# A change to a kernel

A Trainium2 kernel in raw Bass. Each change is traced through the code before it is run; then its result is given, and at the end why.

## The inputs

From the reference program:

~~~python
D_MODEL = 1024
BATCH = 1
SEQ = 128
DEPTH = 1
DEC_BATCH = 1
DEC_SEQ = 256
PAST_LEN = 128
GRID_W = 64
EPS = 1e-6
GLA_HEADS = 4
GLA_DK = 64
GLA_DV = 128
GLA_GATE_RANK = 16
GLA_GATE_NORM = 16.0
GLA_CHUNK = 32
GLA_KEY_W = GLA_HEADS * GLA_DK
GLA_VAL_W = GLA_HEADS * GLA_DV
MLA_HEADS = 4
Q_LORA = 256
KV_LORA = 128
NOPE_DIM = 64
ROPE_DIM = 32
V_DIM = 128
QK_DIM = NOPE_DIM + ROPE_DIM
MLA_OUT_W = MLA_HEADS * V_DIM
ROPE_THETA = 10000.0
ATTN_BLOCK = 128
MIX_W = GLA_VAL_W + MLA_OUT_W
IN_WIDTHS = (GLA_KEY_W, GLA_KEY_W, GLA_VAL_W, GLA_VAL_W, GLA_GATE_RANK, GLA_GATE_RANK, Q_LORA, KV_LORA, ROPE_DIM)
D_IN = sum(IN_WIDTHS)
N_EXPERTS = 64
TOP_K = 8
N_GROUPS = 8
TOPK_GROUPS = 4
D_EXPERT = 256
ROUTED_SCALE = 2.5
MOE_BLOCK = 128
kernel_name = 'hybrid_gla_mla_moe_diffusion_step'
~~~

The reference program's inputs, by name, type and shape:

~~~text
x_prompt: float32 [1, 128, 1024]
x_sample: float32 [1, 256, 1024]
c: float32 [1, 1024]
state_gla_fwd: float32 [1, 1, 4, 64, 128]
state_gla_bwd: float32 [1, 1, 4, 64, 128]
cache_mla_ckv: float32 [1, 1, 128, 128]
cache_mla_krope: float32 [1, 1, 128, 32]
c_ctx: float32 [1024]
w_ada: float32 [1, 1024, 6144]
b_ada: float32 [1, 6144]
g_norm1: float32 [1, 1024]
g_norm2: float32 [1, 1024]
w_in: float32 [1, 1024, 1984]
w_gk_fwd: float32 [1, 16, 256]
b_gk_fwd: float32 [1, 256]
w_gk_bwd: float32 [1, 16, 256]
b_gk_bwd: float32 [1, 256]
g_gla_out: float32 [1, 128]
g_q_lora: float32 [1, 256]
w_uq: float32 [1, 256, 384]
g_kv_lora: float32 [1, 128]
w_ukv: float32 [1, 128, 768]
g_qk_q: float32 [1, 96]
g_qk_k: float32 [1, 96]
w_out: float32 [1, 1024, 1024]
w_router: float32 [1, 1024, 64]
b_router: float32 [1, 64]
w_exp_gate: float32 [1, 64, 1024, 256]
w_exp_up: float32 [1, 64, 1024, 256]
w_exp_down: float32 [1, 64, 256, 1024]
w_sh_gate: float32 [1, 1024, 256]
w_sh_up: float32 [1, 1024, 256]
w_sh_down: float32 [1, 256, 1024]
~~~

## The kernel

This version passes the check below. Parts that the changes do not touch are left out, as marked.

~~~python
from contextlib import ExitStack
import numpy as np
import concourse.bass as bass
from concourse import mybir
F32 = mybir.dt.float32
F32R = mybir.dt.float32r
BF16 = mybir.dt.bfloat16
I32 = mybir.dt.int32
ALU = mybir.AluOpType
ACT = mybir.ActivationFunctionType
AX = mybir.AxisListType
P = 128
D = 1024
NC = D // P
NT = 3
TOK = NT * P
# ... lines 17 to 21 left out
NE, NG, TOPG, TOPK, DE = 64, 8, 4, 8, 256
# ... lines 23 to 26 left out
SLOT = 64
QTR = 32
QPU = P // QTR
PAIR = 2 * P
WIDE = 13
PINNED = (0, 1)
FREE = NE - len(PINNED)
NMAIN = NE // 2
NOVER = 56
NUNIT = NMAIN + NOVER // 2
UNITS = NUNIT + 2
NJOB = NE + NOVER
QMAIN, QOVER = NMAIN * QPU, 2 * NOVER
GCOL = 2 * QPU + 2
def shape_constants():
    i = np.arange(P)
    ident = np.eye(P, dtype=np.float32)
    before = (i[:, None] <= i[None, :]).astype(np.float32)
    after = (i[:, None] >= i[None, :]).astype(np.float32)
    strict = (i[:, None] < i[None, :]).astype(np.float32)
    half = ROPE // 4
# ... lines 48 to 56 left out
    earlier = np.broadcast_to((np.arange(NG)[None, :] < np.arange(NG)[:, None]).reshape(1, NG * NG), (P, NG * NG))
    over = np.broadcast_to(np.arange(NOVER).astype(np.float32), (P, NOVER))
    percol = np.arange(P)[:, None]
    last = 2 * NE * TOK
# ... lines 61 to 63 left out
    slots = np.where(np.isin(i, PINNED), SLOT + QTR, SLOT)[:, None]
    unit, quarter = np.arange(NMAIN)[:, None], np.arange(QPU)[None, :]
    wide = (unit > 0) & (unit <= WIDE)
    first = quarter < np.where(wide, 3, 2)
# ... lines 68 to 70 left out
    turned = np.array([0, 2, 1, 0])[None, :]
    within = np.where(wide, turned, quarter % 2).reshape(1, -1)
    qoff = np.broadcast_to(QTR * np.concatenate([within, (np.arange(QOVER) % 2)[None]], 1), (P, QMAIN + QOVER))
    step = np.broadcast_to(SLOT * np.arange(TOK // SLOT), (P, TOK // SLOT))
    four = np.broadcast_to(4 * np.arange(NOVER // 4), (P, NOVER // 4))
    token = np.broadcast_to((TOK - np.arange(TOK)).astype(np.float32), (P, TOK))
    mine = (i[:, None] // QTR == (np.arange(2 * QPU) % QPU)[None, :]).astype(np.float32)
    number = TOK - i[:, None] - P * np.arange(NT)[None, :]
# ... lines 79 to 103 left out
def build(nc, A, O):
    ctx = ExitStack()
    with ctx:
        base = (nc.sbuf_base + 63) // 64 * 64
        def at(name, off, shape, dt=F32):
            return nc.alloc_sbuf_tensor_at(name, shape, dt, offset=base + int(off * KB))
        def sem(name):
            return ctx.enter_context(nc.semaphore(name))
# ... lines 112 to 160 left out
        ident, strict, ones = (keep[:, k * P:(k + 1) * P] for k in range(3))
        slotrow = keep[:, 3 * P:3 * P + PAIR]
# ... lines 163 to 205 left out
        ps = ctx.enter_context(nc.psum_tensor("ps", [P, 8, 512], F32))
# ... lines 207 to 212 left out
        S = {n: sem(n) for n in names}
# ... lines 214 to 224 left out
        xg = at("xg", 10, [P, 2, D])
        slot_row = at("slot_row", 18, [P, 2], I32)
# ... lines 227 to 234 left out
        posq = at("posq", 5.5, [P, NT, UNITS * QPU])
        jobs = at("jobs", 9.5, [1, NJOB + 2], I32)
        gmov = at("gmov", 182, [P, NT, UNITS, GCOL], F32R)
# ... lines 238 to 242 left out
        raw_dn[1].append([w[:] for w in split_dn])
        yhigh = at("yhigh", 124, [P, 2, D], F32R)
        ylow = at("ylow", 132, [P, 2, D], F32R)
        xs = at("xs", 62, [P, NC, PAIR])
        ys = at("ys", 70, [P, 2, D], F32R)
# ... lines 248 to 256 stand in the diff
            o += CW[n][1]
        def lc(n):
            return late[:, LCW[n][0]:LCW[n][0] + LCW[n][1]]
        token, mine, number = lc("token"), lc("mine"), lc("number")
        gt2 = at("gt2", 22, [P, 2, D])
        h2_dram = nc.dram_tensor("h2_spill", [TOK, D], F32, kind="Internal").ap()
# ... lines 263 to 274 left out
        score, select, weight, picked = (rtile(NT, NE) for _ in range(4))
# ... lines 276 to 280 left out
        posp = rtile(NT, NE)
        ncol = rtile(2)
        rank, wide, narrow, cap, excess, ntile, base, end, pcount = (rtile(1) for _ in range(9))
        kcmp, ownm = rtile(NE), rtile(QMAIN)
        cmpc = rtile(TOK // SLOT)
        owner, owner2, offs = rtile(NOVER), rtile(NOVER), rtile(NOVER)
        poT, gaT = rtile(NT, P), rtile(NT, P)
        pcmp = rtile(NOVER // 4)
        slots = sm(4)
        gtok, gslot = slots[:, 0:2], slots[:, 2:4]
        next_slots = sm(4)
        gtmp = sm(2, 2 * QPU)
        maskb = rtb[:, 0:3 * NE].rearrange("p (t e) -> p t e", e=NE)
        strictb, onesb = rtb[:, 3 * NE:3 * NE + P], rtb[:, 3 * NE + P:3 * NE + 2 * P]
        slotsb, countb = rtb[:, 3 * NE + 2 * P:4 * NE + 2 * P], rtb[:, 4 * NE + 2 * P:]
        ss3, v3, r3, t3 = sm(NT), sm(NT), sm(NT), sm(NT)
        ssa, va = sm(1), sm(1)
# ... lines 298 to 304 stand in the diff
        gu_in = [sem(f"gu_in{k}") for k in range(2)]
        dn_in = [sem(f"dn_in{k}") for k in range(2)]
        block = ctx.enter_context(nc.Block())
        lat = [(0, 0), (1, 1), (1, 2)]
# ... lines 309 to 317 left out
        freed_no, freed_all = {}, 0
# ... lines 319 to 324 left out
        wo = [f"wo{t}{n}" for t in range(NT) for n in range(2)] + [f"sg{t}" for t in range(NT)]
        wo_no = {n: k for k, n in enumerate(wo)}
        hr = [f"{n}{t}{x}" for t in range(NT) for n, x in (("h", 0), ("h", 1), ("r", ""))] \
            + [f"sa{t}" for t in range(NT)] + [f"sd{t}{n}" for t in range(NT) for n in range(2)]
        hr_no = {n: k for k, n in enumerate(hr)}
        NADA = 16
        def mbank(n, w=512):
            return ps[:, 5 + misc_no[n] % 3, 0:w]
        def pbank(n, w=512):
            return ps[:, proj_no[n] % 4, 0:w]
# ... lines 335 to 341 stand in the diff
        last_order = [(n, t) for n in range(2) for t in (1, 2, 0)]
        last_bank = (4, 5, 6, 7, 0, 3)
        scale_order = [(n, s) for n in range(2) for s in (1, 0)]
        @block.sync
        def _(sp):
# ... lines 347 to 412 left out
            sp.wait_ge(S["misc_done"], misc_no["pv2"] + 1)
            sp.dma_start(x1[:, 1:3, :], A["x_sample"][0].rearrange("(t p) d -> p t d", p=P)).then_inc(S["x1_in"], 16)
            sp.wait_ge(S["misc_done"], misc_no["o2"] + 1)
# ... lines 416 to 419 left out
            def load_gu(half, experts, js=(0, 1)):
                for j in js:
                    e = experts[j]
                    sp.dma_start(raw_gu[half][j][:, 0], gate_of(e)).then_inc(gu_in[half], 16)
                    sp.dma_start(raw_gu[half][j][:, 1], up_of(e)).then_inc(gu_in[half], 16)
            def load_dn(half, experts):
                for j, e in enumerate(experts):
                    if half and j:
                        for f in range(2):
                            sp.dma_start(split_dn[f][:], down_of(e)[:, f]).then_inc(dn_in[half], 8 * 2)
                    else:
                        sp.dma_start(whole_dn[half][j][:], down_of(e)).then_inc(dn_in[half], 16)
# ... lines 432 to 437 left out
            def experts_of(unit, js=(0, 1)):
                return [sp.value_load(jobs[0:1, bass.ds(unit * 2 + j, 1)] if not isinstance(unit, int)
                                      else jobs[0:1, unit * 2 + j:unit * 2 + j + 1], min_val=0, max_val=NE - 1) for j in js]
            sp.dma_start(w_shgu[:, 0], rows_pc(A["w_sh_gate"][0], DE)).then_inc(S["shgu_in"], 16)
            sp.dma_start(w_shgu[:, 1], rows_pc(A["w_sh_up"][0], DE)).then_inc(S["shgu_in"], 16)
            sp.dma_start(late[:], A["c_late"]).then_inc(S["late_in"], 16)
            sp.dma_start(whole_dn[0][0][:], down_of(PINNED[0])).then_inc(dn_in[0], 16)
            for t in range(NT):
                if t == 2:
                    sp.wait_ge(S["wo_done"], wo_no["wo21"] + 1)
                    load_gu(0, PINNED)
                    sp.dma_start(whole_dn[0][1][:], down_of(PINNED[1])).then_inc(dn_in[0], 16)
                sp.wait_ge(S["h2_ready"], t + 1)
                sp.dma_start(h2_dram[t * P:(t + 1) * P], h2[:, t]).then_inc(S["h2_out"], 16)
            sp.dma_start(w_shd[:], A["w_sh_down"][0].rearrange("(p c) n -> p c n", c=2)).then_inc(S["shd_in"], 16)
            sp.wait_ge(S["jobs_ready"], 1)
            second = experts_of(1, (0,))
            load_gu(1, second, (0,))
            second += experts_of(1, (1,))
            load_dn(1, second)
# ... lines 458 to 466 stand in the diff
                    sp.wait_ge(S["up_done"], u + 1)
                    load_gu(half, experts)
                    sp.wait_ge(S["y_done"], 2 * u + 4)
                    load_dn(half, experts)
# ... lines 471 to 477 left out
        def _(pe):
            def mm(out, l, r, first, last):
                return nc.tensor.matmul(out, l, r, start=first, stop=last)
            def open_misc(n):
                k = misc_no[n]
                if k >= 3:
                    if misc[k - 3] in act_misc:
                        pe.wait_ge(S["misc_act"], act_misc.index(misc[k - 3]) + 1)
                    else:
                        pe.wait_ge(S["misc_sb"], freed_no[misc[k - 3]])
                return mbank(n)
# ... lines 489 to 559 left out
            first, second = range(NC // 2), range(NC // 2, NC)
# ... lines 561 to 771 left out
            def shared_up(t, cs=range(NC)):
                if cs[0] == 0:
                    pe.wait_ge(S["shgu_in"], 32)
                    pe.wait_ge(S["wo_sb"], wo_no[f"sg{t}"] - 2)
                o = wbank(f"sg{t}")
                for c in cs:
                    last = mm(o, h2T[:, c, t * P:(t + 1) * P], w_shgu[:, :, c, :], c == 0, c == NC - 1)
                if cs[-1] == NC - 1:
                    last.then_inc(S["wo_done"], 1)
            def shared_turn(t):
                pe.wait_ge(S["sh_a_ready"], t + 1)
                o = open_hr(f"sa{t}")
                for f in range(2):
                    last = nc.tensor.transpose(o[:, f * P:(f + 1) * P], sh_a[t][:, f::2], ident)
                last.then_inc(S["hr_done"], 1)
            def shared_down(t):
                pe.wait_ge(S["shd_in"], 16)
                pe.wait_ge(S["hr_sb"], hr_no[f"sa{t}"] + 1)
                for n in range(2):
                    o = open_hr(f"sd{t}{n}")
                    for f in range(2):
                        last = mm(o, sh_aT[t][:, f, :], w_shd[:, f, n * 512:(n + 1) * 512], f == 0, f == 1)
                    last.then_inc(S["hr_done"], 1)
# ... lines 795 to 817 left out
            out_half(2, 1, range(2, NC))
            shared_up(0, range(6))
            h2_t(2)
            shared_up(0, range(6, NC))
# ... lines 822 to 828 stand in the diff
                last.then_inc(S["gates_done"], 1)
            pe.wait_ge(S["mask_ready"], 1)
            pe.wait_ge(S["late_in"], 16)
            o = open_misc("pos")
# ... lines 833 to 835 left out
            last.then_inc(S["misc_done"], 1)
# ... lines 837 to 842 left out
            mm(o[0:NE, NE:NE + 2], lc("minus")[0:1], ident[0:1, 0:2], False, True).then_inc(S["misc_done"], 1)
# ... lines 844 to 846 left out
            mm(o[0:1, 0:NE].rearrange("p (u j) -> p u j", j=2), lc("percol")[0:NE],
               ownm[0:NE].rearrange("e (u q) -> e u q", q=QPU)[:, :, 0::QPU - 1], True, True).then_inc(S["misc_done"], 1)
            pe.wait_ge(S["misc_sb"], freed_no["pos"])
            for n, z in (("tabP", posp), ("tabG", weight)):
                o = open_misc(n)
                if n == "tabG":
                    pe.wait_ge(S["weight_ready"], NT)
# ... lines 854 to 861 stand in the diff
                for t in range(NT):
                    last = mm(o[:, t * QMAIN:(t + 1) * QMAIN], z[0:NE, t, :], ownm[0:NE], True, True)
                last.then_inc(S["misc_done"], 1)
            pe.wait_ge(S["cnt_sb"], 1)
            o = open_misc("start")
# ... lines 867 to 895 stand in the diff
            def up(p, half, wide):
                u = 2 * p + half
                pe.wait_ge(gu_in[half], 64 * p + 64)
                pe.wait_ge(S["gated"], u + 1)
                for c in range(NC):
                    if c == 0:
                        pe.wait_ge(S["xs_act"], 2 * p + half + 1)
                    if c == 4:
                        pe.wait_ge(S["xs_dve"], 2 * p + half + 1)
                    for a, b, j in columns(wide):
                        last = mm(ps[a:b, 0, :], xs[:, c, half * P + a:half * P + b], raw_gu[half][j][:, :, c, :], c == 0, c == NC - 1)
                last.then_inc(S["up_done"], 1)
            def turn(p, half, more):
                u = 2 * p + half
                pe.wait_ge(S["gated"], u + 2)
                pe.wait_ge(S["ast_ready"], u + 1)
                if half == 1:
                    pe.wait_ge(S["next_ready"], p + 2 if more else p + 1)
                for f in range(2):
                    last = nc.tensor.transpose(ps[:, 3, f * P:(f + 1) * P], act_a[:, f::2], ident)
                last.then_inc(S["turned"], 1)
            def down(p, half, wide):
# ... lines 918 to 921 left out
                pe.wait_ge(S["yl_done"], 2 * u + 2)
                for n in range(2):
# ... lines 924 to 926 left out
                    last.then_inc(S["y_done"], 1)
            def scatter(p, half, ks):
                i = 2 * p + half
                pe.wait_ge(S["place_ready"], i + 1)
                pe.wait_ge(S["yl_done"], 2 * i + 2)
                for k in ks:
                    if half or k > 3:
                        pe.wait_ge(S["acc_done"], 6 * i + k - 3)
                    elif k == 2:
                        pe.wait_ge(S["xs_act"], 2 * p + 2)
                    elif k == 3:
                        pe.wait_ge(S["xs_dve"], 2 * p + 2)
                    t, n = k // 2, k % 2
                    for z in range(2):
                        last = mm(ps[:, 4 + (6 * half + k) % 4, :], place[:, 1 - half, t * P:(t + 1) * P],
                                  ys[:, z, n * 512:(n + 1) * 512], z == 0, z == 1)
                    last.then_inc(S["scat_done"], 1)
            def scaled(k, unit, opens):
                n, t = last_order[k]
                h = slice(n * 512, (n + 1) * 512)
                if opens:
# ... lines 948 to 967 stand in the diff
            gate_slots(2)
            pe.wait_ge(S["hr_sb"], len(hr))
            down(0, 0, False)
            up(0, 1, True)
            scatter(0, 1, range(3))
            turn(0, 1, True)
            scatter(0, 1, range(3, 6))
            for half in range(2):
                pe.wait_ge(xg_in[half], 32)
                for n in range(2):
                    pe.wait_ge(S["acc_done"], 9 + 2 * half + n)
# ... lines 979 to 981 left out
            n_pairs = pe.value_load(jobs[0:1, NJOB:NJOB + 1], min_val=NMAIN // 2, max_val=NUNIT // 2)
            final = pe.value_load(jobs[0:1, NJOB + 1:NJOB + 2], min_val=NMAIN // 2 - 1, max_val=NUNIT // 2 - 1)
            def pair(p, wide, more=True):
# ... lines 985 to 988 left out
                if more:
                    pe.wait_ge(S["pick_ready"], p + 2)
# ... lines 991 to 997 left out
                if more:
                    for half in range(2):
                        pe.wait_ge(xg_in[half], 16 * p + 32)
                        for n in range(2):
                            pe.wait_ge(S["acc_done"], 12 * p + 9 + 2 * half + n)
# ... lines 1003 to 1030 left out
        def _(act):
            chain = [0]
            def own(i):
                chain[0] += 1
                i.then_inc(S["act_chain"], 1)
                act.wait_ge(S["act_chain"], chain[0])
# ... lines 1037 to 1131 left out
            def h2_take(t):
                for n in range(1 if t == 2 else 2):
                    act.wait_ge(S["hr_done"], hr_no[f"h{t}{n}"] + 1)
                    nc.scalar.copy(h2T[:, 4 * n:4 * n + 4, t * P:(t + 1) * P],
                                   hbank(f"h{t}{n}").rearrange("p (c j) -> p c j", c=4)).then_inc(S["hr_sb"], 1)
            def scores_take(t):
                act.wait_ge(S["hr_done"], hr_no[f"r{t}"] + 1)
                nc.scalar.activation(score[:, t, :], hbank(f"r{t}", NE), ACT.Exp, scale=-1.0).then_inc(S["score_ready"], 1)
                act.wait_ge(S["score_ready"], t + 1)
                act.sem_inc(S["hr_sb"], 1)
            def shared_silu(t):
                if t:
                    act.wait_ge(S["sh_a_ready"], t)
                act.wait_ge(S["wo_done"], wo_no[f"sg{t}"] + 1)
                nc.scalar.activation(sh_sil[:], wbank(f"sg{t}")[:, 0:DE], ACT.Silu).then_inc(S["sh_sil_ready"], 1)
            def shared_turned(t):
                act.wait_ge(S["hr_done"], hr_no[f"sa{t}"] + 1)
                nc.scalar.copy(sh_aT[t][:].rearrange("p f j -> p (f j)"), hbank(f"sa{t}", 2 * P)).then_inc(S["hr_sb"], 1)
            def shared_out(t):
                act.wait_ge(S["h2_out"], 16 * NT)
                for n in range(2):
                    act.wait_ge(S["hr_done"], hr_no[f"sd{t}{n}"] + 1)
                    nc.scalar.copy(acc[:, t, n * 512:(n + 1) * 512], hbank(f"sd{t}{n}")).then_inc(S["hr_sb"], 1)
# ... lines 1155 to 1162 left out
            act.wait_ge(S["hr_sb"], hr_no["h20"] + 1)
            act.wait_ge(S["h21_taken"], 1)
            act.sem_inc(S["hr_sb"], 1)
            scores_take(2)
            shared_silu(0)
            shared_silu(1)
# ... lines 1169 to 1176 stand in the diff
                act.wait_ge(S["gated"], u + 1)
                nc.scalar.activation(sil[:], ps[:, 0, 0:DE], ACT.Silu).then_inc(S["silu_done"], 1)
            def take_turned(p, half):
                u = 2 * p + half
                act.wait_ge(S["turned"], u + 2)
                act.wait_ge(S["y_done"], 2 * u + 2)
                nc.scalar.copy(ast[:].rearrange("p f s -> p (f s)"), ps[:, 3, 0:2 * P]).then_inc(S["ast_ready"], 1)
            def high_y(p, half):
                u = 2 * p + half
                act.wait_ge(S["scat_done"], 6 * u + 6)
                for n in range(2):
                    act.wait_ge(S["y_done"], 2 * u + n + 3)
                    nc.scalar.copy(ys[:, 0, n * 512:(n + 1) * 512], ps[:, 1 + n, :]).then_inc(S["yh_done"], 1)
            def tokens(p, half):
                act.wait_ge(S["xt_done"], 4 * p + 2 * half + 1)
                nc.scalar.copy(xs[:, 0:4, half * P:(half + 1) * P], ps[:, 4 + 2 * half, :].rearrange("p (c s) -> p c s", c=4))\
# ... lines 1193 to 1202 stand in the diff
            take_turned(0, 1)
            act.wait_ge(S["up_done"], 2)
            tokens(1, 0)
            tokens(1, 1)
            high_y(0, 1)
            act.wait_ge(S["shared_done"], 1)
            n_pairs = act.value_load(jobs[0:1, NJOB:NJOB + 1], min_val=NMAIN // 2, max_val=NUNIT // 2)
            final = act.value_load(jobs[0:1, NJOB + 1:NJOB + 2], min_val=NMAIN // 2 - 1, max_val=NUNIT // 2 - 1)
            with act.Fori(1, final) as p:
# ... lines 1212 to 1216 left out
                act.wait_ge(S["up_done"], 2 * p + 2)
# ... lines 1218 to 1229 left out
        def _(dve):
            V = nc.vector
            chain = [0]
            def own(i):
                chain[0] += 1
                i.then_inc(S["dve_chain"], 1)
                dve.wait_ge(S["dve_chain"], chain[0])
# ... lines 1237 to 1244 left out
            def take(n):
                dve.wait_ge(S["misc_done"], misc_no[n] + 1)
                return mbank(n)
            def freed(i):
                i.then_inc(S["misc_sb"], 1)
# ... lines 1250 to 1273 left out
            for h in range(2):
# ... lines 1275 to 1278 left out
                turned = ps[:, 5 if h else 3, 16 * h:16 * h + 16].rearrange("p (c j s) -> p c j s", j=2, s=2)
# ... lines 1280 to 1491 left out
                    V.tensor_tensor(xtmp[:, h], wbank(f"wo{t}{n}"), gt1[:, s, h], ALU.mult).then_inc(S["wo_sb"], 1)
# ... lines 1493 to 1514 left out
                    V.scalar_tensor_tensor(h2[:, t], h2[:, t], r, add2[:, s], ALU.mult, ALU.add).then_inc(S["h2_ready"], 1)
                    return
                own(V.scalar_tensor_tensor(h2[:, t], x1[:, t], r, mul2[s][:], ALU.mult, ALU.mult))
                V.tensor_tensor(h2[:, t], h2[:, t], add2[:, s], ALU.add).then_inc(S["h2_ready"], 1)
# ... lines 1519 to 1546 left out
                own(V.tensor_tensor(tie, tie, tc("earlier").unsqueeze(1).to_broadcast([P, n, NG * NG]), ALU.mult))
# ... lines 1548 to 1566 left out
            def weights(a, b):
# ... lines 1568 to 1573 left out
                V.scalar_tensor_tensor(weight[:, a:b], weight[:, a:b], SCALE_OUT,
                                       wsum[:, a:b].unsqueeze(2).to_broadcast([P, n, NE]), ALU.mult, ALU.mult).then_inc(S["weight_ready"], 1)
# ... lines 1576 to 1583 left out
            residual(2, (0,))
            route(1, 2)
            residual(2, (1,))
            norm2(2)
            weights(1, 2)
# ... lines 1589 to 1594 stand in the diff
                V.tensor_tensor(sh_a[t][:], wbank(f"sg{t}")[:, DE:], sh_sil[:], ALU.mult).then_inc(S["wo_sb"], 1)
                dve.wait_ge(S["wo_sb"], wo_no[f"sg{t}"] + 1)
                dve.sem_inc(S["sh_a_ready"], 1)
            i = take("pos")
            freed(V.scalar_tensor_tensor(posp, i[:, 0:NT * NE].rearrange("p (t e) -> p t e", t=NT), 1.0, picked, ALU.add, ALU.mult))
            i = take("key")
            own(V.tensor_copy(ncol[0:NE], i[0:NE, NE:NE + 2]))
            freed(V.tensor_scalar(kcmp[0:NE], i[0:NE, 0:NE], ncol[0:NE, 0:1], None, ALU.is_gt))
            dve.wait_ge(S["misc_sb"], freed_no["key"])
            own(V.tensor_reduce(rank[0:NE], kcmp[0:NE], AX.X, ALU.add))
            V.tensor_scalar(ownm[0:NE], lc("rankof")[0:NE], rank[0:NE], None, ALU.is_equal).then_inc(S["ownm_ready"], 1)
            weights(2, NT)
            i = take("tabR")
# ... lines 1608 to 1618 stand in the diff
            own(V.tensor_tensor(excess[0:NE], ncol[0:NE, 1:2], cap[0:NE], ALU.subtract))
            own(V.tensor_scalar(cmpc[0:NE], lc("step")[0:NE], excess[0:NE], None, ALU.is_lt))
            V.tensor_reduce(ntile[0:NE], cmpc[0:NE], AX.X, ALU.add).then_inc(S["cnt_sb"], 1)
# ... lines 1622 to 1636 stand in the diff
                V.tensor_tensor(pick[:].rearrange("p t (j s) -> p t j s", s=QTR),
                                slotrow.rearrange("p (j s) -> p j s", s=QTR).unsqueeze(1).to_broadcast([P, NT, 2 * QPU, QTR]),
                                cols_.unsqueeze(3).to_broadcast([P, NT, 2 * QPU, QTR]), ALU.is_equal).then_inc(S["pick_ready"], 1)
            def gate_slots(p, bank=3):
                dve.wait_ge(S["gates_done"], p + 1)
                o = ps[:, bank, PAIR:PAIR + 2 * GCOL].rearrange("p (k g) -> p k g", k=2)
                V.tensor_scalar(slot_row[:].unsqueeze(2), o[:, :, 2 * QPU:2 * QPU + 1], -1.0, float(TOK), ALU.mult, ALU.add).then_inc(S["row_ready"], 1)
                V.tensor_copy(next_slots[:, 0:2].unsqueeze(2), o[:, :, 2 * QPU:2 * QPU + 1])
                V.tensor_tensor(gtmp, o[:, :, 0:2 * QPU], mine.unsqueeze(1).to_broadcast([P, 2, 2 * QPU]), ALU.mult).then_inc(S["gtmp_ready"], 1)
# ... lines 1646 to 1653 stand in the diff
            dve.wait_ge(S["misc_sb"], freed_no["start"])
            ov = lc("over")[0:NE]
            own(V.tensor_tensor(end[0:NE], base[0:NE], ntile[0:NE], ALU.add))
            own(V.tensor_scalar(owner[0:NE], ov, base[0:NE], None, ALU.is_ge))
            own(V.tensor_scalar(owner2[0:NE], ov, end[0:NE], None, ALU.is_lt))
# ... lines 1659 to 1664 stand in the diff
            dve.wait_ge(S["misc_sb"], freed_no["overR"])
            own(V.tensor_reduce(pcount[0:1], pcmp[0:1], AX.X, ALU.add))
            own(V.tensor_scalar(jobs[0:1, NJOB:NJOB + 1], pcount[0:1], float(NMAIN // 2), None, ALU.add))
            own(V.tensor_scalar(jobs[0:1, NJOB + 1:NJOB + 2], pcount[0:1], float(NMAIN // 2 - 1), None, ALU.add))
            i = take("overJ")
            V.memset(posq[:, :, QMAIN + QOVER:], -1.0)
            freed(V.scalar_tensor_tensor(posq[:, :, QMAIN:QMAIN + QOVER], i[:, 0:NT * QOVER].rearrange("p (t j) -> p t j", t=NT), -1.0,
                                         off[:, :, QMAIN:].to_broadcast([P, NT, QOVER]), ALU.add, ALU.subtract))
            V.memset(gmov[:, :, NUNIT:, :].bitcast(F32), 0.0)
            gates(take("overK"), NMAIN, NUNIT)
            dve.wait_ge(S["misc_sb"], freed_no["overK"])
# ... lines 1676 to 1697 stand in the diff
                    dve.wait_ge(S["yh_done"], 2 * u + n + 1)
                    h = slice(n * 512, (n + 1) * 512)
                    V.tensor_tensor(ys[:, 1, h], ps[:, 1 + n, :], ys[:].bitcast(F32)[:, 0, h], ALU.subtract).then_inc(S["yl_done"], 1)
            def add_scattered(p, half):
                i = 2 * p + half
                for k in range(6):
# ... lines 1704 to 1720 stand in the diff
            gated(0, 1)
            dve.wait_ge(S["hr_sb"], len(hr))
            add_scattered(0, 1)
            dve.wait_ge(S["up_done"], 2)
            tokens(1, 0)
            tokens(1, 1)
# ... lines 1727 to 1729 left out
            n_pairs = dve.value_load(jobs[0:1, NJOB:NJOB + 1], min_val=NMAIN // 2, max_val=NUNIT // 2)
            final = dve.value_load(jobs[0:1, NJOB + 1:NJOB + 2], min_val=NMAIN // 2 - 1, max_val=NUNIT // 2 - 1)
            def scaled_y(p, half):
                u = 2 * p + half
                dve.wait_ge(S["scat_done"], 6 * u + 6)
                for n in range(2):
                    dve.wait_ge(S["y_done"], 2 * u + n + 3)
# ... lines 1737 to 1741 left out
                    if half == 0:
                        dve.wait_ge(S["scaled_sb"], 2 * n + 2)
                        dve.sem_inc(S["yl_done"], 1)
                    else:
                        last.then_inc(S["yl_done"], 1)
                if half == 0:
                    for k, (n, s) in enumerate(scale_order):
                        h = slice(n * 512, (n + 1) * 512)
                        dve.wait_ge(S["high_sb"], k + 1)
                        V.tensor_tensor(ylow[:, s, h], yscaled[:, s, h], yhigh[:].bitcast(F32)[:, s, h], ALU.subtract).then_inc(S["low_sb"], 1)
# ... lines 1752 to 1754 left out
            with dve.Fori(1, final) as p:
                dve.wait_ge(S["gates_done"], p + 1)
# ... lines 1757 to 1764 left out
                dve.wait_ge(S["up_done"], 2 * p + 2)
# ... lines 1766 to 1770 left out
            with dve.Fori(final, n_pairs) as p:
# ... lines 1772 to 1775 left out
                dve.wait_ge(S["acc_done"], 12 * p + 6)
# ... lines 1777 to 1783 left out
                for k, (n, t) in enumerate(last_order):
                    dve.wait_ge(S["scat_done"], 12 * p + 13 + k)
                    h = slice(n * 512, (n + 1) * 512)
                    V.tensor_tensor(x1[:, t, h], x1[:, t, h], ps[:, last_bank[k], :], ALU.add).then_inc(S["y_ready"], 1)
        @block.gpsimd
        def _(pool):
            G = nc.gpsimd
            pool.wait_ge(S["ada1_used"], 2 * NC)
            G.memset(modrow[:], 0.0).then_inc(S["modrow_zero"], 1)
# ... lines 1793 to 1802 left out
            pool.sem_inc(S["krope_ready"], 1)
            pool.wait_ge(S["qe_ready"], 1)
            G.memset(stateP[:], 0.0).then_inc(S["zero_ready"], 1)
            for t in range(NT):
                pool.wait_ge(S["proj_sb"], proj_no[f"g{t}"] + 1)
                gw = g_sb[:, t, :].rearrange("p (h w) -> p h w", h=GH)
                G.tensor_tensor(gw, gw, row("g_gla_out").unsqueeze(1).to_broadcast([P, GH, GDV]), ALU.mult)\
                    .then_inc(S["mix_ready"], 1)
            def gather(p):
                pool.wait_ge(S["row_ready"], p + 1)
                pool.sem_inc(S["row_taken"], 1)
                for half in range(2):
# ... lines 1815 to 1825 stand in the diff
                pool.wait_ge(S["xt_done"], 4 * p + 4)
                gather(p + 1)
_OUTS = [("y_prompt", (1, P, D)), ("y_sample", (1, 2 * P, D)), ("new_fwd", (1, 1, GH, GDK, GDV)),
         ("new_bwd", (1, 1, GH, GDK, GDV)), ("new_ckv", (1, 1, P, KL)), ("new_krope", (1, 1, P, ROPE))]
# ... lines 1830 to 1862 left out
~~~

## The check

Each version is built for the chip and then run in the instruction-level simulator with its race detector on. The run must end, and the outputs must be finite and agree with the reference within bounds. A version can fail by a data race, a semaphore race, a deadlock, NaN or inf, wrong values, a read of memory that it has not written, or a refusal by the build. The simulator fills memory that was never written with NaN and refuses most reads of bytes that still belong to an earlier tile.

## Change 1, to the kernel above

~~~diff
--- before.py
+++ after.py
@@ -248,9 +248,10 @@
         yscaled = at("yscaled", 70, [P, 2, D])
         pick = at("pick", 190, [P, NT, PAIR], F32R)
         place = at("place", 193, [P, 2, TOK], F32R)
-        act_a = at("act_a", 196, [P, DE])
-        ast = at("ast", 197, [P, 2, P])
-        sil = at("sil", 198, [P, DE])
+        first_pick = at("first_pick", 193, [P, NT, P], F32R)
+        act_a = at("act_a", 172, [P, DE])
+        ast = at("ast", 173, [P, 2, P])
+        sil = at("sil", 122, [P, DE])
         LCW, o = {}, 0
         for n in LATE:
             LCW[n] = (o, CW[n][1])
@@ -298,7 +299,7 @@
         names2 = ("x1_in w_router_in shgu_in shd_in late_in x1_ready sq_done h2_ready "
                  "score_ready mask_ready cnt_sb ownm_ready owner_ready jobs_ready tables_ready sh_sil_ready sh_a_ready "
                  "begun weight_ready h21_taken x1_half sq_half xm_ready h2_out row_ready row_taken xt_done next_ready shared_done gt2_in scaled_sb high_sb low_sb z_ready y_ready y_out "
-                 "pick_ready gtmp_ready xs_act xs_dve gates_done slots_done place_ready up_done silu_done gated "
+                 "first_pick first_gates first_row pick_ready gtmp_ready xs_act xs_dve gates_done slots_done place_ready up_done silu_done gated "
                  "turned ast_ready y_done yh_done yl_done scat_done acc_done").split()
         S.update({n: sem(n) for n in names2})
         xg_in = [sem(f"xg_in{k}") for k in range(2)]
@@ -335,7 +336,7 @@
         def wbank(n):
             return ps[:, (4, 2, 3)[wo_no[n] % 3], :]
         def hbank(n, w=512):
-            if n[0:3] in ("sd1", "sd2"):
+            if n[0:2] == "sd":
                 return ps[:, 1 + int(n[3]), 0:w]
             return ps[:, hr_no[n] % 2, 0:w]
         combos = [(0, 0), (1, 0), (0, 1), (1, 2)]
@@ -458,9 +459,15 @@
             sp.wait_ge(S["wo_done"], wo_no["sg2"] + 1)
             sp.wait_ge(S["begun"], 1)
             load_gu(1, second, (1,))
+            for half in range(2):
+                experts = experts_of(half + 2)
+                sp.wait_ge(S["up_done"], half + 1)
+                load_gu(half, experts)
+                sp.wait_ge(S["y_done"], 2 * half + 4)
+                load_dn(half, experts)
             sp.wait_ge(S["tables_ready"], 1)
             n_pairs = sp.value_load(jobs[0:1, NJOB:NJOB + 1], min_val=NMAIN // 2, max_val=NUNIT // 2)
-            with sp.Fori(0, n_pairs - 1) as p:
+            with sp.Fori(1, n_pairs - 1) as p:
                 for half in range(2):
                     u = 2 * p + half
                     experts = experts_of(u + 2)
@@ -822,7 +829,7 @@
             router(2)
             shared_up(1, range(6))
             def gate_slots(first, bank=3):
-                for k in range(2):
+                for k in range(first == 0, 2) if isinstance(first, int) else range(2):
                     for t in range(NT):
                         g = gmov[:, t, first + k, :] if isinstance(first, int) else gmov[:, t, bass.ds(first + k, 1), :].rearrange("p a b -> p (a b)")
                         last = mm(ps[:, bank, PAIR + k * GCOL:PAIR + (k + 1) * GCOL], pick[:, t, k * P:(k + 1) * P], g, t == 0, t == NT - 1)
@@ -854,8 +861,12 @@
                 for t in range(NT):
                     last = nc.tensor.transpose(o[0:NE, t * P:(t + 1) * P], z[:, t, :], ident)
                 last.then_inc(S["misc_done"], 1)
+            pe.wait_ge(S["first_pick"], 1)
+            for t in range(NT):
+                last = mm(ps[:, 1, PAIR:PAIR + GCOL], first_pick[:, t, :], gmov[:, t, 0, :], t == 0, t == NT - 1)
+            last.then_inc(S["first_gates"], 1)
+            shared_up(2, range(3))
             shared_turn(0)
-            shared_up(2, range(3))
             pe.wait_ge(S["misc_sb"], freed_no["tabG"])
             for n, z in (("tabJ", poT), ("tabK", gaT)):
                 o = open_misc(n)
@@ -867,29 +878,30 @@
             mm(o[0:NE, 0:1], strict[0:NE, 0:NE], ntile[0:NE], True, True).then_inc(S["misc_done"], 1)
             shared_up(2, range(3, NC))
             pe.wait_ge(S["pick_ready"], 1)
-            gate_slots(0, 2)
+            pe.wait_ge(S["hr_sb"], hr_no["sa0"] + 1)
+            gate_slots(0, 1)
             shared_turn(1)
-            shared_turn(2)
-            shared_down(0)
-            pe.wait_ge(S["owner_ready"], 1)
-            o = open_misc("overR")
-            mm(o[0:1, 0:NOVER], lc("percol")[0:NE], owner[0:NE], True, True)
-            mm(o[0:1, NOVER:NOVER + 1], ntile[0:NE], ones[0:NE, 0:1], True, True).then_inc(S["misc_done"], 1)
-            halves = owner[0:NE].unsqueeze(2).to_broadcast([NE, NOVER, 2])
-            o = open_misc("overJ")
-            for t in range(NT):
-                w = o[:, t * QOVER:(t + 1) * QOVER].rearrange("p (j h) -> p j h", h=2)
-                mm(w, poT[0:NE, t, :], halves, True, False)
-                last = mm(w, ones[0:NE], offs[0:NE].unsqueeze(2).to_broadcast([NE, NOVER, 2]), False, True)
-            last.then_inc(S["misc_done"], 1)
-            o = open_misc("overK")
-            for t in range(NT):
-                w = o[:, t * QOVER:(t + 1) * QOVER].rearrange("p (j h) -> p j h", h=2)
-                last = mm(w, gaT[0:NE, t, :], halves, True, True)
-            last.then_inc(S["misc_done"], 1)
-            def tokens_t(half, n):
+            def over_tables():
+                pe.wait_ge(S["owner_ready"], 1)
+                o = open_misc("overR")
+                mm(o[0:1, 0:NOVER], lc("percol")[0:NE], owner[0:NE], True, True)
+                mm(o[0:1, NOVER:NOVER + 1], ntile[0:NE], ones[0:NE, 0:1], True, True).then_inc(S["misc_done"], 1)
+                halves = owner[0:NE].unsqueeze(2).to_broadcast([NE, NOVER, 2])
+                o = open_misc("overJ")
+                for t in range(NT):
+                    w = o[:, t * QOVER:(t + 1) * QOVER].rearrange("p (j h) -> p j h", h=2)
+                    mm(w, poT[0:NE, t, :], halves, True, False)
+                    last = mm(w, ones[0:NE], offs[0:NE].unsqueeze(2).to_broadcast([NE, NOVER, 2]), False, True)
+                last.then_inc(S["misc_done"], 1)
+                o = open_misc("overK")
+                for t in range(NT):
+                    w = o[:, t * QOVER:(t + 1) * QOVER].rearrange("p (j h) -> p j h", h=2)
+                    last = mm(w, gaT[0:NE, t, :], halves, True, True)
+                last.then_inc(S["misc_done"], 1)
+            def tokens_t(half, n, first=False):
+                bank = 2 if first and n else 4 + 2 * half + n
                 for c in range(4):
-                    last = nc.tensor.transpose(ps[:, 4 + 2 * half + n, c * P:(c + 1) * P], xg[:, half, 4 * n + c::NC], ident)
+                    last = nc.tensor.transpose(ps[:, bank, c * P:(c + 1) * P], xg[:, half, 4 * n + c::NC], ident)
                 last.then_inc(S["xt_done"], 1)
             def columns(wide):
                 return ((0, 32, 0), (32, 64, 0), (64, 96, 0 if wide else 1), (96, P, 1))
@@ -948,20 +960,26 @@
                     mm(ps[:, last_bank[k], :], place[:, unit, t * P:(t + 1) * P], yhigh[:, min(t, 1), h], True, False)
                     return mm(ps[:, last_bank[k], :], place[:, unit, t * P:(t + 1) * P], ylow[:, min(t, 1), h], False, False)
                 return mm(ps[:, last_bank[k], :], place[:, unit, t * P:(t + 1) * P].bitcast(F32), yscaled[:, min(t, 1), h], False, True)
-            pe.wait_ge(S["wo_sb"], len(wo))
-            pe.wait_ge(S["misc_sb"], freed_all)
             pe.sem_inc(S["turned"], 1)
             pe.sem_inc(S["y_done"], 2)
             pe.sem_inc(S["scat_done"], 6)
-            for half in range(2):
-                pe.wait_ge(xg_in[half], 16)
-                for n in range(2):
-                    tokens_t(half, n)
-            pe.wait_ge(S["hr_sb"], hr_no["sd01"] + 1)
+            pe.wait_ge(S["wo_sb"], wo_no["sg1"] + 1)
+            pe.wait_ge(xg_in[0], 16)
+            for n in range(2):
+                tokens_t(0, n, True)
+            pe.wait_ge(S["hr_sb"], hr_no["sa1"] + 1)
+            up(0, 0, False)
             pe.wait_ge(S["next_ready"], 1)
-            up(0, 0, False)
+            shared_turn(2)
+            pe.wait_ge(S["hr_sb"], hr_no["sa2"] + 1)
+            shared_down(0)
+            turn(0, 0, True)
+            over_tables()
             shared_down(1)
-            turn(0, 0, True)
+            pe.wait_ge(S["misc_sb"], freed_all)
+            pe.wait_ge(xg_in[1], 16)
+            for n in range(2):
+                tokens_t(1, n)
             shared_down(2)
             pe.wait_ge(S["pick_ready"], 2)
             pe.wait_ge(S["ast_ready"], 2)
@@ -1169,8 +1187,6 @@
             shared_turned(0)
             shared_silu(2)
             shared_turned(1)
-            shared_turned(2)
-            shared_out(0)
             def silu(p, half):
                 u = 2 * p + half
                 act.wait_ge(S["up_done"], u + 1)
@@ -1193,10 +1209,12 @@
                     .then_inc(S["xs_act"], 1)
             act.sem_inc(S["ast_ready"], 1)
             tokens(0, 0)
+            silu(0, 0)
+            shared_turned(2)
+            shared_out(0)
+            take_turned(0, 0)
+            shared_out(1)
             tokens(0, 1)
-            silu(0, 0)
-            shared_out(1)
-            take_turned(0, 0)
             shared_out(2)
             high_y(0, 0)
             silu(0, 1)
@@ -1589,6 +1607,8 @@
             dve.wait_ge(S["hr_done"], hr_no["h21"] + 1)
             V.tensor_copy(h2T[:, 4:8, 2 * P:3 * P], hbank("h21").rearrange("p (c j) -> p c j", c=4)).then_inc(S["h21_taken"], 1)
             dve.wait_ge(S["late_in"], 16)
+            V.memset(gmov[:, :, 0:NUNIT, 2 * QPU + 1:].bitcast(F32), 0.0)
+            V.tensor_copy(gmov[:, :, 0:NUNIT, 2 * QPU:2 * QPU + 1], number.unsqueeze(2).unsqueeze(3).to_broadcast([P, NT, NUNIT, 1]))
             route(2, NT)
             def shared_act(t):
                 dve.wait_ge(S["sh_sil_ready"], t + 1)
@@ -1608,11 +1628,31 @@
             freed(V.tensor_copy(jobs[0:1, 0:NE], i[0:1, 0:NE]))
             dve.wait_ge(S["misc_sb"], freed_no["tabR"])
             dve.sem_inc(S["jobs_ready"], 1)
-            shared_act(0)
+            off = lc("qoff").unsqueeze(1)
+            dve.wait_ge(S["weight_ready"], NT)
+            pinned_gate = weight[:, :, 0:2].unsqueeze(3).to_broadcast([P, NT, 2, QPU // 2])
+            high_, low_ = (gmov[:, :, 0, k * QPU:(k + 1) * QPU].rearrange("p t (e q) -> p t e q", e=2) for k in range(2))
+            V.tensor_copy(high_, pinned_gate)
+            for e in PINNED:
+                quarters = slice(e * QPU // 2, (e + 1) * QPU // 2)
+                last = V.scalar_tensor_tensor(posq[:, :, quarters], posp[:, :, e:e + 1].to_broadcast([P, NT, QPU // 2]), -1.0,
+                                              off[:, :, quarters].to_broadcast([P, NT, QPU // 2]), ALU.add, ALU.subtract)
+            own(last)
+            V.tensor_tensor(low_, pinned_gate, high_.bitcast(F32), ALU.subtract)
+            V.tensor_tensor(first_pick[:].rearrange("p t (j s) -> p t j s", s=QTR),
+                            slotrow[:, 0:P].rearrange("p (j s) -> p j s", s=QTR).unsqueeze(1).to_broadcast([P, NT, QPU, QTR]),
+                            posq[:, :, 0:QPU].unsqueeze(3).to_broadcast([P, NT, QPU, QTR]), ALU.is_equal).then_inc(S["first_pick"], 1)
             i = take("tabP")
             freed(V.tensor_copy(poT[0:NE].rearrange("p t j -> p (t j)"), i[0:NE, 0:TOK]))
+            dve.wait_ge(S["first_gates"], 1)
+            o = ps[:, 1, PAIR:PAIR + GCOL]
+            V.tensor_scalar(slot_row[:, 0:1], o[:, 2 * QPU:2 * QPU + 1], -1.0, float(TOK), ALU.mult, ALU.add).then_inc(S["first_row"], 1)
+            V.tensor_copy(next_slots[:, 0:1], o[:, 2 * QPU:2 * QPU + 1])
+            own(V.tensor_tensor(gtmp[:, 0, :], o[:, 0:2 * QPU], mine, ALU.mult))
+            V.tensor_reduce(next_slots[:, 2:3], gtmp[:, 0, :], AX.X, ALU.add)
             i = take("tabG")
             freed(V.tensor_copy(gaT[0:NE].rearrange("p t j -> p (t j)"), i[0:NE, 0:TOK]))
+            shared_act(0)
             V.tensor_scalar(wide[0:NE], rank[0:NE], float(WIDE), float(QTR), ALU.is_lt, ALU.mult)
             own(V.tensor_scalar(narrow[0:NE], rank[0:NE], float(FREE - WIDE), float(QTR), ALU.is_ge, ALU.mult))
             own(V.scalar_tensor_tensor(cap[0:NE], wide[0:NE], lc("slots")[0:NE], narrow[0:NE], ALU.add, ALU.subtract))
@@ -1622,15 +1662,14 @@
             dve.wait_ge(S["cnt_sb"], 1)
             shared_act(1)
             i = take("tabJ")
-            off = lc("qoff").unsqueeze(1)
-            freed(V.scalar_tensor_tensor(posq[:, :, 0:QMAIN], i[:, 0:NT * QMAIN].rearrange("p (t j) -> p t j", t=NT), -1.0,
-                                         off[:, :, 0:QMAIN].to_broadcast([P, NT, QMAIN]), ALU.add, ALU.subtract))
+            freed(V.scalar_tensor_tensor(posq[:, :, QPU:QMAIN], i[:, 0:NT * QMAIN].rearrange("p (t j) -> p t j", t=NT)[:, :, QPU:], -1.0,
+                                         off[:, :, QPU:QMAIN].to_broadcast([P, NT, QMAIN - QPU]), ALU.add, ALU.subtract))
             def gates(i, a, b):
                 i = i[:, 0:NT * (b - a) * QPU].rearrange("p (t u j) -> p t u j", t=NT, j=QPU)
+                if a == 0:
+                    a, i = 1, i[:, :, 1:]
                 own(V.tensor_copy(gmov[:, :, a:b, 0:QPU], i))
                 freed(V.tensor_tensor(gmov[:, :, a:b, QPU:2 * QPU], i, gmov[:].bitcast(F32)[:, :, a:b, 0:QPU], ALU.subtract))
-            V.memset(gmov[:, :, 0:NUNIT, 2 * QPU + 1:].bitcast(F32), 0.0)
-            V.tensor_copy(gmov[:, :, 0:NUNIT, 2 * QPU:2 * QPU + 1], number.unsqueeze(2).unsqueeze(3).to_broadcast([P, NT, NUNIT, 1]))
             gates(take("tabK"), 0, NMAIN)
             def picks(p):
                 cols_ = posq[:, :, bass.ds(p * 2 * QPU, 2 * QPU)] if not isinstance(p, int) else posq[:, :, p * 2 * QPU:(p + 1) * 2 * QPU]
@@ -1646,8 +1685,16 @@
                 dve.wait_ge(S["gtmp_ready"], p + 1)
                 V.tensor_reduce(next_slots[:, 2:4], gtmp, AX.X, ALU.add).then_inc(S["next_ready"], 1)
             dve.wait_ge(S["misc_sb"], freed_no["tabK"])
-            picks(0)
-            gate_slots(0, 2)
+            V.tensor_tensor(pick[:, :, P:].rearrange("p t (j s) -> p t j s", s=QTR),
+                            slotrow[:, P:].rearrange("p (j s) -> p j s", s=QTR).unsqueeze(1).to_broadcast([P, NT, QPU, QTR]),
+                            posq[:, :, QPU:2 * QPU].unsqueeze(3).to_broadcast([P, NT, QPU, QTR]), ALU.is_equal).then_inc(S["pick_ready"], 1)
+            dve.wait_ge(S["gates_done"], 1)
+            o = ps[:, 1, PAIR + GCOL:PAIR + 2 * GCOL]
+            V.tensor_scalar(slot_row[:, 1:2], o[:, 2 * QPU:2 * QPU + 1], -1.0, float(TOK), ALU.mult, ALU.add).then_inc(S["row_ready"], 1)
+            V.tensor_copy(next_slots[:, 1:2], o[:, 2 * QPU:2 * QPU + 1])
+            V.tensor_tensor(gtmp[:, 1, :], o[:, 0:2 * QPU], mine, ALU.mult).then_inc(S["gtmp_ready"], 1)
+            dve.wait_ge(S["gtmp_ready"], 1)
+            V.tensor_reduce(next_slots[:, 3:4], gtmp[:, 1, :], AX.X, ALU.add).then_inc(S["next_ready"], 1)
             shared_act(2)
             i = take("start")
             freed(V.tensor_copy(base[0:NE], i[0:NE, 0:1]))
@@ -1659,6 +1706,30 @@
             own(V.tensor_tensor(owner[0:NE], owner[0:NE], owner2[0:NE], ALU.mult))
             own(V.tensor_scalar(offs[0:NE], ov, base[0:NE], -float(SLOT), ALU.subtract, ALU.mult))
             V.scalar_tensor_tensor(offs[0:NE], offs[0:NE], cap[0:NE], owner[0:NE], ALU.subtract, ALU.mult).then_inc(S["owner_ready"], 1)
+            def take_slots(p):
+                dve.wait_ge(S["next_ready"], p + 1)
+                V.tensor_copy(slots, next_slots).then_inc(S["slots_done"], 1)
+                dve.wait_ge(S["slots_done"], p + 1)
+            def places(k):
+                V.tensor_scalar(place[:, k, :], token, gtok[:, k:k + 1], None, ALU.is_equal).then_inc(S["place_ready"], 1)
+            def tokens(p, half, bank=None):
+                dve.wait_ge(S["xt_done"], 4 * p + 2 * half + 2)
+                V.tensor_copy(xs[:, 4:8, half * P:(half + 1) * P], ps[:, bank or 5 + 2 * half, :].rearrange("p (c s) -> p c s", c=4))\
+                    .then_inc(S["xs_dve"], 1)
+            def gated(p, half):
+                u = 2 * p + half
+                dve.wait_ge(S["silu_done"], u + 1)
+                dve.wait_ge(S["turned"], u + 1)
+                V.scalar_tensor_tensor(act_a[:], ps[:, 0, DE:2 * DE], gslot[:, half:half + 1], sil[:], ALU.mult, ALU.mult)\
+                    .then_inc(S["gated"], 1)
+            dve.sem_inc(S["gated"], 1)
+            take_slots(0)
+            tokens(0, 0, 2)
+            dve.sem_inc(S["place_ready"], 1)
+            places(0)
+            dve.sem_inc(S["yl_done"], 2)
+            dve.sem_inc(S["acc_done"], 6)
+            gated(0, 0)
             i = take("overR")
             own(V.tensor_copy(jobs[0:1, NE:NJOB], i[0:1, 0:NOVER]))
             freed(V.tensor_scalar(pcmp[0:1], lc("four")[0:1], i[0:1, NOVER:NOVER + 1], None, ALU.is_lt))
@@ -1676,22 +1747,6 @@
             dve.sem_inc(S["tables_ready"], 1)
             dve.wait_ge(S["misc_sb"], freed_all)
             dve.sem_inc(S["shared_done"], 1)
-            def take_slots(p):
-                dve.wait_ge(S["next_ready"], p + 1)
-                V.tensor_copy(slots, next_slots).then_inc(S["slots_done"], 1)
-                dve.wait_ge(S["slots_done"], p + 1)
-            def places(k):
-                V.tensor_scalar(place[:, k, :], token, gtok[:, k:k + 1], None, ALU.is_equal).then_inc(S["place_ready"], 1)
-            def tokens(p, half):
-                dve.wait_ge(S["xt_done"], 4 * p + 2 * half + 2)
-                V.tensor_copy(xs[:, 4:8, half * P:(half + 1) * P], ps[:, 5 + 2 * half, :].rearrange("p (c s) -> p c s", c=4))\
-                    .then_inc(S["xs_dve"], 1)
-            def gated(p, half):
-                u = 2 * p + half
-                dve.wait_ge(S["silu_done"], u + 1)
-                dve.wait_ge(S["turned"], u + 1)
-                V.scalar_tensor_tensor(act_a[:], ps[:, 0, DE:2 * DE], gslot[:, half:half + 1], sil[:], ALU.mult, ALU.mult)\
-                    .then_inc(S["gated"], 1)
             def low_y(p, half):
                 u = 2 * p + half
                 for n in range(2):
@@ -1704,17 +1759,8 @@
                     dve.wait_ge(S["scat_done"], 6 * i + k + 1)
                     a = acc[:, k // 2, k % 2 * 512:(k % 2 + 1) * 512]
                     V.tensor_tensor(a, a, ps[:, 4 + (6 * half + k) % 4, :], ALU.add).then_inc(S["acc_done"], 1)
-            dve.sem_inc(S["gated"], 1)
-            tokens(0, 0)
+            picks(1)
             tokens(0, 1)
-            take_slots(0)
-            dve.sem_inc(S["place_ready"], 1)
-            places(0)
-            dve.sem_inc(S["yl_done"], 2)
-            dve.sem_inc(S["acc_done"], 6)
-            dve.wait_ge(S["gates_done"], 1)
-            picks(1)
-            gated(0, 0)
             gate_slots(1)
             places(1)
             low_y(0, 0)
@@ -1815,11 +1861,18 @@
                     G.indirect_dma_start(xg[:, half], None, h2_dram, bass.IndirectOffsetOnAxis(ap=slot_row[:, half:half + 1], axis=0),
                                          bounds_check=TOK - 1, oob_is_err=False)\
                         .then_inc(xg_in[half], 16)
-            pool.wait_ge(S["h2_out"], 16 * NT)
+            pool.wait_ge(S["h2_ready"], 1)
             G.memset(xg[:], 0.0).then_inc(S["pool_chain"], 1)
             pool.wait_ge(S["pool_chain"], NT + 5)
-            gather(0)
+            pool.wait_ge(S["h2_out"], 16 * NT)
+            pool.wait_ge(S["first_row"], 1)
+            G.indirect_dma_start(xg[:, 0], None, h2_dram, bass.IndirectOffsetOnAxis(ap=slot_row[:, 0:1], axis=0),
+                                 bounds_check=TOK - 1, oob_is_err=False).then_inc(xg_in[0], 16)
             pool.sem_inc(S["begun"], 1)
+            pool.wait_ge(S["row_ready"], 1)
+            pool.sem_inc(S["row_taken"], 1)
+            G.indirect_dma_start(xg[:, 1], None, h2_dram, bass.IndirectOffsetOnAxis(ap=slot_row[:, 1:2], axis=0),
+                                 bounds_check=TOK - 1, oob_is_err=False).then_inc(xg_in[1], 16)
             pool.wait_ge(S["tables_ready"], 1)
             final = pool.value_load(jobs[0:1, NJOB + 1:NJOB + 2], min_val=NMAIN // 2 - 1, max_val=NUNIT // 2 - 1)
             with pool.Fori(0, final) as p:
~~~

### Trace

1. Hunks in order.
- Layout: `first_pick` at 193 (1.5 KiB); `act_a` to 172, `ast` to 173, `sil` to 122.
- Three semaphores: `first_pick`, `first_gates`, `first_row`.
- `hbank`: `sd0*` goes to banks 1 and 2.
- SP: trip p=0 is unrolled ahead of `tables_ready`; the loop starts at 1.
- PE `gate_slots`: k starts at 1 when first is 0. First-unit gates go to bank 1, cols 256:266. `over_tables` becomes a function, `tokens_t` can use bank 2, and the opening is reordered.
- ACT: `silu(0,0)` precedes `shared_turned(2)`.
- DVE: gmov constants written early, pinned posq/gates, first slots, helpers moved, `gated(0,0)` before the overflow tables.
- Pool: xg memset waits only `h2_ready` 1; the gather is split by half.

2. Layout. `place` is 2*384*4 = 3072 B, 193 to 196, so `first_pick` (193 to 194.5) aliases `place[:,0]`. `places(0)` writes those bytes. DVE earlier executes `dve.wait_ge(S["first_gates"], 1)`, which the last matmul reading `first_pick` increments. Ordered. gmov ends at 182+7.27, pick at 193, so neither meets it. Who held 172 to 174, 122 to 123 and 193 before is in left-out lines.

3. Pinned values: does unit 0 match the table? e=0 takes quarters 0:2 and e=1 quarters 2:4, the non-wide split for experts 0 and 1; `load_gu(0, PINNED)` loads the same pair. posq = posp-1-qoff, as in the tabJ form. `high_` is [P,3,2,2] on both sides. `own(last)` waits on an instruction behind the `high_` copy in DVE's strict FIFO, before `low_` reads it. Columns 8 and 9 of gmov are written after `late_in`, ahead of the `first_pick` increment. tabJ now writes posq[4:128] and `gates` writes units 1..31, so unit 0 is kept. Every byte read by the first gate matmul has a writer.

4. Bank 1. Its earlier user is h21 (7%2=1), copied by DVE before `first_pick`. First gates write cols 256:266; DVE reads them after `first_gates`. Could `shared_turn(0)` (sa0, bank 1) collide with those reads? It waits `sh_a_ready` 1, and `shared_act(0)` now stands after the reads and tabG, so no. PSUM must be guarded by bank and quadrant, as the Trainium skill's PSUM page says, and this does so. The second half: PE waits `hr_sb` 10 (sa0 taken), then `gate_slots(0, 1)` with `range(True, 2)`, k=1 only, cols 266:276. DVE reads after `gates_done` 1. The next bank 1 writer, sa2, comes behind `pe.wait_ge(S["next_ready"], 1)`, raised after the reads.

5. Slots. `slot_row[:, 0:1]`, `next_slots` 0 and 2 come first; 1 and 3 later. `row_ready`, `gtmp_ready`, `next_ready` each rise once, so `gate_slots(1)` still expects 2. Its overwrite of slot_row follows gates_done 2, behind PE's `xg_in[1]` 16 and `xg_in[0]` 16, so both gathers have finished.

6. Opening on PE. wo_sb 8 means sg0 (bank 4) and sg1 (bank 2) are read. `tokens_t(0, 0, True)` uses bank 4, n=1 uses bank 2; DVE calls `tokens(0, 0, 2)`, matching. Bank 5 stays with misc. `up(0,0)` writes bank 0 after hr_sb 11, so sa1 (bank 0) is taken. The removed `wo_sb` 9 wait guarded bank 3 (sg2): `turn(0,0)` writes bank 3 after gated 2, and DVE raises that after `shared_act(2)`. The removed early `freed_all` returns before `tokens_t(1, n)` on banks 6 and 7.

7. shared_down. sd00 is bank 1 after hr_sb 12 (sa2 taken); sd01 is bank 2, whose token copy finished before `up` passed `xs_dve` 1. sd10 needs hr_sb 13, sd11 needs 14. The body of `open_hr` is left out; a distance of two would give exactly these. `down(0,0)` reuses 1 and 2 after hr_sb 18.

8. Is there a cycle?
- DVE runs shared_act(1), tabJ, tabK, pick, gates_done 1, shared_act(2), start, owner, then waits xt_done 2.
- PE reaches `tokens_t(0)` without needing anything later than shared_act(1) and the first gather, which needs first_row and h2_out.
- `up` needs gated 1, raised just before the DVE token copy.
- ACT: shared_turned(1), tokens(0,0), silu(0,0), shared_turned(2), shared_out(0), take_turned(0,0).
- PE: up, shared_turn(2), shared_down(0), turn(0,0) (gated 2 from silu_done 1), over_tables, shared_down(1), tokens_t(1). ACT takes shared_out(1) before `tokens(0, 1)`, so sd20 opens.
- DVE takes overR/J/K, picks(1), tokens(0,1) at xt_done 4. No cycle closes.

9. gate_slots(2) writes bank 3 after ast_ready 2 (take_turned has read it) and pick_ready 2. `picks(1)` overwrites `pick` after DVE's earlier gates_done 1 wait. Both hold.

10. SP. `experts_of(2)` and `(3)` read jobs 4..7, complete at jobs_ready; DVE's concurrent jobs writes start at 64. The waits up_done 1, y_done 4, up_done 2, y_done 6 equal the old p=0 trip. Loop p=1 gives u=2: up_done 3, y_done 8. PE's first `down` needs nothing from these loads, and Pool's later gathers need tables_ready from DVE, not SP. At the end n_pairs-1 is at least 15.

11. Early lifetimes. `begun` now fires after the first gather issues instead of after row_ready; raw_gu[1][1] still waits sg2. The xg memset at 10 to 18 now needs only h2_ready 1, while residual and norm work for later tiles may run. gmov at 182 and posq at 5.5 are written sooner as well, and xs at 62 to 70 is filled before the last shared tile. The previous owners are not printed, so none of these can be shown to collide; printed neighbours (posq ends 8.4, jobs 9.5, slot_row 18, gt2 22) do not overlap xg.

12. Pool: the memset is followed by the `pool_chain` wait, then h2_out 48 and first_row, before the gather writes xg[:,0]. `xg_in[0]` and `[1]` reach 16 here, 32 at the next gather, as PE expects.

13. Weighing: every printed count, bank and read has a closing line. The riskiest printed access is the bank 1 sharing, closed by `shared_act(0)` after the reads and the `next_ready` wait. The remaining exposure is an unprinted earlier owner of a moved buffer, which would appear as a data race. The forecast is a pass.

Verdict before the run: it passes the check (chance of passing: 71 in 100).

### Result

The version passed the check. It also gave the right result on a Trainium2 chip.

## Why change 1 passed

A near version failed with a data race:

~~~text
PsumBankConflict: PSUM bank conflict (core 0): PE WRITE(ps) and the earlier Activation READ(ps) both use PSUM bank 1, partitions 0-31, and nothing orders them: the earlier instruction is Activation instruction #92 and engine PE is only synchronized with Activation instructions through #91.
Prior Instruction I-2729 : ACT TensorCopy wait:S[hr_done]>=10 out=[dt.float32@sh_aT0_121_set:[[256, 128], [1, 256]]] in=[dt.float32@ps_set+512:[[4096, 128], [1, 256]]]  update:S[hr_sb]++1
[cut]
~~~

From that version to this one:

~~~diff
--- before.py
+++ after.py
@@ -879,4 +879,5 @@
             shared_up(2, range(3, NC))
             pe.wait_ge(S["pick_ready"], 1)
+            pe.wait_ge(S["hr_sb"], hr_no["sa0"] + 1)
             gate_slots(0, 1)
             shared_turn(1)
@@ -969,7 +970,7 @@
             pe.wait_ge(S["hr_sb"], hr_no["sa1"] + 1)
             up(0, 0, False)
+            pe.wait_ge(S["next_ready"], 1)
             shared_turn(2)
             pe.wait_ge(S["hr_sb"], hr_no["sa2"] + 1)
-            pe.wait_ge(S["next_ready"], 1)
             shared_down(0)
             turn(0, 0, True)
~~~

It could most easily have broken in PSUM bank 1, which now holds both the gate columns and the shared-expert turns. `sa0` has `hr_no` 9, so `hbank` puts it in bank 1; ACT's `shared_turned(0)` copies columns 0:256 from there. `gate_slots(0, 1)` then writes columns 266:276 of the same bank.

The line that keeps it right is `pe.wait_ge(S["hr_sb"], hr_no["sa0"] + 1)`, a wait for 10 just before `gate_slots(0, 1)`. `pick_ready` does not order PE after ACT's `shared_turned(0)` copy. In the near version that wait is missing. The message shows ACT's copy waiting `S[hr_done]>=10`, reading `ps_set+512` (bank 1) into `sh_aT0`, with PE synchronized only through the instruction before it. The part of the message shown does not name the PE instruction; it is likely the first matmul of `gate_slots(0, 1)`.

Disjoint columns do not help. The deciding rule is in the message and in the Trainium skill's PSUM page: two engines collide by bank and quadrant. In the kernel before the change, these gates went to bank 2.

The near diff's other hunk moves `next_ready` ahead of `shared_turn(2)`. DVE's gate reads already precede `shared_act(2)`, which raises `sh_a_ready` 3, so it likely did not cause this message (not run alone).

The trace in hindsight. Step 4 decided it: it names the `hr_sb` 10 wait for `sa0` before the second gate matmuls.



False in step 8: "without needing anything later than shared_act(1) and the first gather"; PE first passes `pe.wait_ge(S["pick_ready"], 1)`, raised after tabJ and tabK. DVE reaches that without `tokens_t`, so no cycle follows.

Step 7 rested on the left-out body of `open_hr`, and steps 2 and 11 on unprinted earlier owners; the pass settles those for the simulator's run, and the chip gave the right result.

To carry over. When gate or other small results move into a PSUM bank that another tile uses, check that the writer waits for every engine still reading that bank, even where the columns differ.
